# Inverse square roots through one ScalarE function with a shared Newton step, and reordered and reshaped VectorE work around the norms

A Trainium2 kernel in Tile, reviewed for correctness before it was run.

## The reference

~~~python
import jax, jax.numpy as jnp
from jax import lax
import numpy as np
D_MODEL = 2048
BATCH = 1
SEQ = 256
DEPTH = 1
DEC_BATCH = 8
DEC_SEQ = 4
PAST_LEN = 2048
PAGE_SIZE = 128
D_MIX = D_MODEL
D_CONV = D_MIX // 2
N_CONV_HEADS = 4
D_POOL = D_MIX - D_CONV
N_POOL_GROUPS = 4
POOL_GROUP_W = D_POOL // N_POOL_GROUPS
POOL_WINDOWS = (2, 4, 8, 16)
POOL_MAX = 16
CONV_W = 31
D_FF = 4 * D_MODEL
D_IN = 2 * D_CONV + D_POOL
EPS = 1e-6
kernel_name = "hymba_style_conformer_conv_multiscale_pool_decoder_step"
def rmsnorm(x, g):
    xf = x.astype(jnp.float32)
    y = xf * lax.rsqrt(jnp.mean(xf * xf, axis=-1, keepdims=True) + EPS)
    return (y * g.astype(jnp.float32)).astype(x.dtype)
def layernorm(x, g, b):
    xf = x.astype(jnp.float32)
    mu = jnp.mean(xf, axis=-1, keepdims=True)
    var = jnp.mean(jnp.square(xf - mu), axis=-1, keepdims=True)
    y = (xf - mu) * lax.rsqrt(var + EPS)
    return (y * g.astype(jnp.float32) + b.astype(jnp.float32)).astype(x.dtype)
def depthwise_causal_conv(u_ext, w, b):
    c = u_ext.shape[-1]
    y = lax.conv_general_dilated(
        u_ext, w[:, None, :].astype(u_ext.dtype), window_strides=(1,), padding="VALID",
        dimension_numbers=("NWC", "WIO", "NWC"), feature_group_count=c)
    return y + b
def multiscale_pool(z_ext, pos0):
    bsz, L, _ = z_ext.shape
    H = POOL_MAX - 1
    T = L - H
    zf = z_ext.astype(jnp.float32).reshape(bsz, L, N_POOL_GROUPS, POOL_GROUP_W)
    cs = jnp.concatenate([jnp.zeros_like(zf[:, :1]), jnp.cumsum(zf, axis=1)], axis=1)
    win = jnp.array(POOL_WINDOWS, dtype=jnp.int32)
    hi = H + 1 + jnp.arange(T, dtype=jnp.int32)
    lo = hi[:, None] - win[None, :]
    g_idx = jnp.arange(N_POOL_GROUPS)[None, :]
    s = cs[:, hi] - cs[:, lo, g_idx]
    pos = pos0 + jnp.arange(T, dtype=jnp.int32)
    cnt = jnp.minimum(win[None, :], pos[:, None] + 1).astype(jnp.float32)
    d = s / cnt[None, :, :, None] - zf[:, H:]
    return d.astype(z_ext.dtype)
def trunk_layer(x, hist_conv, hist_pool, pos0, norm1_g, w_in, b_in, conv_w, conv_b,
                ln_g, ln_b, pool_w, pool_scale, w_out, norm2_g, w_ff1, w_ff2):
    bsz, T, _ = x.shape
    h = rmsnorm(x, norm1_g)
    proj = jnp.einsum("btd,de->bte", h, w_in) + b_in
    a, gate, z = proj[..., :D_CONV], proj[..., D_CONV:2 * D_CONV], proj[..., 2 * D_CONV:]
    u = a * jax.nn.sigmoid(gate)
    u_ext = jnp.concatenate([hist_conv.astype(u.dtype), u], axis=1)
    c = jax.nn.silu(layernorm(depthwise_causal_conv(u_ext, conv_w, conv_b), ln_g, ln_b))
    z_ext = jnp.concatenate([hist_pool.astype(z.dtype), z], axis=1)
    d = multiscale_pool(z_ext, pos0)
    p = jnp.einsum("btgc,gce->btge", d, pool_w).reshape(bsz, T, D_POOL) * pool_scale
    mix = jnp.concatenate([c, p], axis=-1)
    x = x + jnp.einsum("btm,md->btd", mix, w_out)
    h2 = rmsnorm(x, norm2_g)
    f = jnp.square(jax.nn.relu(jnp.einsum("btd,df->btf", h2, w_ff1)))
    x = x + jnp.einsum("btf,fd->btd", f, w_ff2)
    return x, u_ext[:, -(CONV_W - 1):], z_ext[:, -(POOL_MAX - 1):]
def setup_inputs(seed: int = 0) -> dict:
    key = jax.random.key(seed)
    ks = jax.random.split(key, 20)
    n = jax.random.normal
    f32 = jnp.float32
    return {
        "x_prompt": n(ks[0], (BATCH, SEQ, D_MODEL), f32),
        "x_sample": n(ks[1], (DEC_BATCH, DEC_SEQ, D_MODEL), f32),
        "state_conv": 0.5 * n(ks[2], (DEPTH, DEC_BATCH, CONV_W - 1, D_CONV), f32),
        "state_pool": n(ks[3], (DEPTH, DEC_BATCH, POOL_MAX - 1, D_POOL), f32),
        "norm1_g": 1.0 + 0.02 * n(ks[4], (DEPTH, D_MODEL), f32),
        "w_in": n(ks[5], (DEPTH, D_MODEL, D_IN), f32) * D_MODEL ** -0.5,
        "b_in": 0.02 * n(ks[6], (DEPTH, D_IN), f32),
        "conv_w": n(ks[7], (DEPTH, CONV_W, D_CONV), f32) * CONV_W ** -0.5,
        "conv_b": 0.02 * n(ks[8], (DEPTH, D_CONV), f32),
        "ln_g": 1.0 + 0.02 * n(ks[9], (DEPTH, D_CONV), f32),
        "ln_b": 0.02 * n(ks[10], (DEPTH, D_CONV), f32),
        "pool_w": n(ks[11], (DEPTH, N_POOL_GROUPS, POOL_GROUP_W, POOL_GROUP_W), f32) * POOL_GROUP_W ** -0.5,
        "pool_scale": 1.0 + 0.1 * n(ks[12], (DEPTH, D_POOL), f32),
        "w_out": n(ks[13], (DEPTH, D_MIX, D_MODEL), f32) * D_MIX ** -0.5,
        "norm2_g": 1.0 + 0.02 * n(ks[14], (DEPTH, D_MODEL), f32),
        "w_ff1": n(ks[15], (DEPTH, D_MODEL, D_FF), f32) * D_MODEL ** -0.5,
        "w_ff2": n(ks[16], (DEPTH, D_FF, D_MODEL), f32) * D_FF ** -0.5,
        "norm_f": 1.0 + 0.02 * n(ks[17], (D_MODEL,), f32),
    }
def reference(x_prompt, x_sample, state_conv, state_pool, norm1_g, w_in, b_in, conv_w, conv_b,
              ln_g, ln_b, pool_w, pool_scale, w_out, norm2_g, w_ff1, w_ff2, norm_f):
    xp, xs = x_prompt, x_sample
    conv_p, pool_p, conv_s, pool_s = [], [], [], []
    zc = jnp.zeros((BATCH, CONV_W - 1, D_CONV), x_prompt.dtype)
    zp = jnp.zeros((BATCH, POOL_MAX - 1, D_POOL), x_prompt.dtype)
    for l in range(DEPTH):
        params = (norm1_g[l], w_in[l], b_in[l], conv_w[l], conv_b[l], ln_g[l], ln_b[l],
                  pool_w[l], pool_scale[l], w_out[l], norm2_g[l], w_ff1[l], w_ff2[l])
        xp, cp, pp = trunk_layer(xp, zc, zp, 0, *params)
        xs, cs_, ps_ = trunk_layer(xs, state_conv[l], state_pool[l], PAST_LEN, *params)
        conv_p.append(cp); pool_p.append(pp); conv_s.append(cs_); pool_s.append(ps_)
    y_prompt = rmsnorm(xp, norm_f)
    y_sample = rmsnorm(xs, norm_f)
    new_conv_prompt = jnp.stack(conv_p, axis=0)
    new_pool_prompt = jnp.stack(pool_p, axis=0)
    new_conv_sample = jnp.stack(conv_s, axis=0)
    new_pool_sample = jnp.stack(pool_s, axis=0)
    return (y_prompt, y_sample, new_conv_prompt, new_pool_prompt, new_conv_sample, new_pool_sample)
_drawn_inputs = setup_inputs
def setup_inputs(seed=0):
    import zlib
    import numpy as np
    out = dict(_drawn_inputs(seed))
    spreads = {}
    factors = {'conv_b': 3.792, 'ln_g': 6.448, 'ln_b': 7.948, 'norm2_g': 3.435, 'norm_f': 2.812}
    for name, (base, spread) in spreads.items():
        noise = np.random.default_rng([zlib.crc32(name.encode()), seed]).standard_normal(out[name].shape)
        drawn = base * np.exp(spread * noise) if base else spread * noise
        out[name] = __import__('jax').numpy.asarray(drawn.astype(out[name].dtype))
    for name, factor in factors.items():
        out[name] = (out[name] * factor).astype(out[name].dtype)
    return out
~~~

## The kernel before

This version passed the check below.

~~~python
import itertools
from contextlib import ExitStack, contextmanager, nullcontext
import concourse.bass as bass
import concourse.tile as tile
from concourse import mybir
from concourse._compat import with_exitstack
from concourse.masks import make_identity
F32 = mybir.dt.float32
F32R = mybir.dt.float32r
AF = mybir.ActivationFunctionType
ALU = mybir.AluOpType
AX = mybir.AxisListType
PSUM = bass.MemoryType.PSUM
P = 128
D = 2048
SEQ = 256
NB, NS = 8, 4
T = SEQ + NB * NS
TB = T // 3
DC = DP = 1024
DFF = 8192
CW = 31
CH = CW - 1
PH = 15
POOL_MAX = 16
EPS = 1e-6
KT = D // P
N8 = DC // P
WINDOWS = (2, 4, 8, 16)
FCH = 2048
US = CH + NS
UO = CH + SEQ
UL = UO + NB * US
ZS = PH + NS
ZO = PH + SEQ
ZL = ZO + NB * ZS
LATER = 1000000
GROUPS = (3, 2, 1, 0)
SEQUENCE = [(_s[0], int(_s[1])) for _s in "c0 c1 c2 c3 c4 p3 c5 p2 P3 c6 p1 P2 p0 P1 c7 P0".split()]
def weight_blocks():
    yield "pool_w", 0, (0, P)
    for kind, i in SEQUENCE:
        if kind != "P":
            cols = (i * P, DC + i * P) if kind == "c" else (2 * DC + 2 * i * P, 2 * DC + (2 * i + 1) * P)
            for r in range(0, D, 1024):
                yield "w_in", r, cols
    for r in (DC, 0):
        for c in range(0, D, 256):
            yield "w_out", r, (c, c + P)
    for ch in range(0, DFF, FCH):
        for c in range(ch, ch + FCH, 256):
            for r in range(0, D, 1024):
                yield "w_ff1", r, (c, c + P)
        for c in range(0, D, 256):
            for r in range(ch, ch + FCH, 1024):
                yield "w_ff2", r, (c, c + P)
TURN = "110100" * 4 + "01" * 6 + "1100" * 3
WAYS = {"c2": "GVGV", "c3": "GDGG", "c4": "GDGD", "p3": "GDDG", "c5": "GDGD", "c": "GGGV", "p": "GVVG", "w0": "VV", "w": "GG", "ff": "VV"}
VEC = (("norm1_g", 16), ("b_in", 24), ("conv_b", 8), ("ln_g", 8), ("ln_b", 8), ("pool_scale", 8), ("norm2_g", 16), ("norm_f", 16))
OFF, NV = {}, 0
for _k, _n in VEC:
    OFF[_k] = NV
    NV += _n
NG = VEC[0][1]
CWO = NV
NV += N8 * CW
@with_exitstack
def trunk_kernel(ctx: ExitStack, tc: tile.TileContext, io):
    nc = tc.nc
    const = ctx.enter_context(tc.tile_pool(name="const", bufs=1))
    rowp = ctx.enter_context(tc.tile_pool(name="rowp", bufs=2))
    wraw = ctx.enter_context(tc.tile_pool(name="wraw", bufs=6))
    wspl = ctx.enter_context(tc.tile_pool(name="wspl", bufs=5))
    actp = ctx.enter_context(tc.tile_pool(name="actp", bufs=8))
    tmpp = ctx.enter_context(tc.tile_pool(name="tmpp", bufs=8))
    prdp = ctx.enter_context(tc.tile_pool(name="prdp", bufs=2))
    acc = ctx.enter_context(tc.tile_pool(name="acc", bufs=2, space=PSUM))
    cvp = ctx.enter_context(tc.tile_pool(name="cvp", bufs=2, space=PSUM))
    msp = ctx.enter_context(tc.tile_pool(name="msp", bufs=1, space=PSUM))
    seen = {}
    def nm(s):
        seen[s] = seen.get(s, 0) + 1
        return f"{s}{seen[s]}"
    @contextmanager
    def later(by=LATER):
        tc.cur_priority += by
        yield
        tc.cur_priority -= by
    def row(name):
        return rowp.tile([P, T], F32, name=nm(name), tag="row")
    def rows(t):
        return t[:, 1:3, :], t[:, 0:4:3, :]
    def act2(name, **kw):
        return rows(actp.tile([P, 4, T], F32R, name=nm(name), **(kw or {"tag": "act"})))
    def tmp(name, n=T, tag="tmp", bufs=2):
        return tmpp.tile([P, n], F32, name=nm(name), tag=tag, bufs=bufs)
    def ms(name):
        return msp.tile([P, 2, 512], F32, name=nm(name), tag="ms")
    def f32(t):
        return t.bitcast(F32)
    def both(r):
        return r[:, None, :T].to_broadcast([P, 2, T])
    def windows(ap, n):
        (step, parts), (far, groups), (near, size) = ap.ap
        return bass.AP(ap.tensor, ap.offset, [[step, parts], [far, groups], [near, size - n + 1], [near, n]])
    def samples(ap, n):
        return ap.rearrange("p (b t) -> p b t", t=n)
    vec = const.tile([P, NV], F32, name="vec")
    xT = const.tile([P, KT, T], F32, name="xT")
    u_all = const.tile([P, N8, UL], F32, name="u_all")
    zp = ctx.enter_context(tc.tile_pool(name="zp", bufs=1))
    z_all = zp.tile([P, N8, ZL], F32, name="z_all", tag="z")
    def v(key, j):
        return vec[:, OFF[key] + j : OFF[key] + j + 1]
    def raw_tile():
        return wraw.tile([P, 4, 256], F32, name=nm("wr"), tag="wr")
    blocks = iter(range(5, io["w"].shape[0]))
    def load():
        src, raw = io["w"][next(blocks)], []
        for h in range(2):
            raw.append((raw_tile(), src[:, 4 * h : 4 * h + 4, :]))
            nc.sync.dma_start(*raw[-1])
        return raw
    def load_pool(g):
        raw, src = raw_tile(), io["w"][0]
        nc.sync.dma_start(raw[:, 0:2, :], src[:, 2 * g : 2 * g + 2, :])
        return raw
    raws = []
    def by_pair(t):
        return t[:].rearrange("p (i k) c -> p i k c", i=2)
    def first_weights(k, queue, blocks):
        src = io["w"][1 + k // 8 : 4 + k // 8 : 2].rearrange("b p k c -> p b k c")
        queue.dma_start(raws[k // 2][:, blocks], src[:, blocks, k % 8 : k % 8 + 2, :])
    def first_load(k):
        raws.append(by_pair(raw_tile()))
        nc.sync.dma_start(xT[:, k : k + 2, :], io["xT"][:, k : k + 2, :])
        if k:
            first_weights(k, nc.sync, slice(0, 2))
        else:
            first_weights(k, nc.scalar, slice(0, 1))
            first_weights(k, nc.sync, slice(1, 2))
    nc.sync.dma_start(vec[:, 0:NG], io["vec"][:, 0:NG])
    for k in range(0, 12, 2):
        first_load(k)
    ones = const.tile([P, P], F32, name="ones")
    nc.vector.memset(ones, 1.0 / DC)
    few = const.tile([P, 1], F32, name="few")
    def load_table(func, src):
        return nc.scalar.activation(few[: src.shape[0], :], src, func)
    load_table(AF.Sqrt, ones[:, 0:1])
    warm = ms("warm")
    for j in range(9):
        nc.tensor.matmul(warm[:, 0, 0:P], ones, ones, start=True, stop=True)
    ident = const.tile([TB, TB], F32, name="ident", padded_shape=[TB, TB + 40])
    make_identity(nc, ident)
    rcnt = const.tile([P, 2 * POOL_MAX - 3], F32, name="rcnt")
    for w in WINDOWS:
        for t in range(w - 1):
            nc.gpsimd.memset(rcnt[:, w - 2 + t : w - 1 + t], w / (t + 1))
    nc.gpsimd.memset(u_all[:, :, 0:CH], 0.0)
    means = const.tile([P, P], F32R, name="means")
    nc.vector.tensor_scalar(means, ones, DC / D, None, op0=ALU.mult)
    means_c = const.tile([P, P], F32R, name="means_c")
    nc.gpsimd.tensor_scalar(means_c, ones, 1.0, None, op0=ALU.mult)
    cst = const.tile([P, 48], F32, name="cst")
    eps, mean_d = cst[:, 0:1], cst[:, 1:2]
    nc.vector.memset(eps, EPS)
    nc.vector.memset(mean_d, 1.0 / D)
    def inverse_root(mean, root, y, out):
        nc.vector.reciprocal(y, root)
        nc.vector.scalar_tensor_tensor(out=root, in0=mean, scalar=EPS, in1=y, op0=ALU.add, op1=ALU.mult)
        nc.vector.scalar_tensor_tensor(out=root, in0=root, scalar=-0.5, in1=y, op0=ALU.mult, op1=ALU.mult)
        nc.vector.scalar_tensor_tensor(out=out, in0=root, scalar=1.5, in1=y, op0=ALU.add, op1=ALU.mult)
    def rsqrt_sums(parts, scale, after=None):
        pq = ms("pt")
        pt = pq[:, 0, :]
        for n, t in enumerate(parts):
            for j in range(3):
                last = mm(pt[:TB, j : j + 1], t[:, j * TB : (j + 1) * TB], ones[:, 0:1], start=n + j == 0, stop=n == len(parts) - 1 and j == 2)
        st = const.tile([TB, 12], F32, name=nm("st"))
        s = [st[:, 3 * j : 3 * j + 3] for j in range(4)]
        nc.vector.tensor_scalar(s[0], pt[:TB, 0:3], scale * DC, EPS, op0=ALU.mult, op1=ALU.add)
        nc.scalar.activation(s[1], s[0], AF.Sqrt)
        if after is not None:
            load_table(after, s[1][:, 0:1])
        nc.vector.reciprocal(s[2], s[1])
        nc.vector.tensor_tensor(s[3], s[2], s[2], op=ALU.mult)
        nc.vector.scalar_tensor_tensor(out=s[3], in0=s[3], scalar=-0.5, in1=s[0], op0=ALU.mult, op1=ALU.mult)
        nc.vector.scalar_tensor_tensor(out=s[2], in0=s[3], scalar=1.5, in1=s[2], op0=ALU.add, op1=ALU.mult)
        return s[2], pq[:, 1, :T], last
    def spread(sums):
        s, pr, _ = sums
        for j in range(3):
            last = mm(pr[:, j * TB : (j + 1) * TB], s[:, j : j + 1].to_broadcast([TB, P]), ident, start=j == 0, stop=j == 2)
        return pr, last
    turns = {}
    def split_part(raw, src, hi, lo, way):
        nc.scalar.copy(hi, raw)
        if way == "D":
            nc.scalar.activation(lo, f32(hi), AF.Copy, scale=-1.0)
            nc.gpsimd.dma_start(lo, src, accum_op=ALU.add)
        elif way == "V":
            nc.vector.tensor_tensor(lo, raw, f32(hi), op=ALU.subtract)
        else:
            for j in range(0, raw.shape[1], 2):
                nc.gpsimd.tensor_tensor(lo[:, j : j + 2, :], raw[:, j : j + 2, :], f32(hi[:, j : j + 2, :]), op=ALU.subtract)
    def spl():
        return [wspl.tile([P, 4, 256], F32R, name=nm("w" + part), tag="w" + part) for part in ("hi", "lo")]
    def columns(hi, lo, k, m):
        return hi[:, k, m * P : (m + 1) * P], lo[:, k, m * P : (m + 1) * P]
    def split(halves, stage="ff"):
        parts = []
        for raw, src in halves:
            turns[stage] = turns.get(stage, -1) + 1
            parts.append(spl())
            ways = WAYS.get(stage) or WAYS[stage[0]]
            split_part(raw, src, *parts[-1], ways[turns[stage] % len(ways)])
        return lambda k, m: columns(*parts[k // 4], k % 4, m)
    chain = []
    def mm(*args, **kw):
        with tc.issue_after(chain[-1]) if chain else nullcontext():
            last = nc.tensor.matmul(*args, **kw)
        if chain:
            chain[0] = last.ins
        return last
    def gemm(banks, rhs, m_outer=False, between={}, classes="", by_part=False):
        n = len(rhs)
        gets = ready.pop(0)
        todo, begins = [], {}
        if by_part:
            for k in range(0, n, 2):
                sets = [range(len(banks))] if k else [range(2), range(2, len(banks))]
                for last, ms_ in enumerate(sets, 1 - len(sets)):
                    for part, (w, x) in enumerate(((0, 0), (1, 0), (0, 1))):
                        if last == 0:
                            begins[len(todo)] = (k, None, k + 1)[part]
                        todo += [(k + (1 - d if x else d), m, w, x) for m in ms_ for d in range(2)]
        else:
            pairs = [(k, m) for k in range(0, n, 2) for m in range(len(banks))]
            if m_outer:
                pairs.sort(key=lambda km: km[1])
            for k, m in pairs:
                if m == 0:
                    begins[len(todo)] = k
                todo += [(k + d, m, w, x) for d, w, x in ((0, 0, 0), (1, 0, 0), (0, 1, 0), (1, 1, 0), (1, 0, 1), (0, 0, 1))]
        head = todo[: len(classes)]
        for j, c in enumerate(classes):
            todo[j] = next(p for p in head if (p[0] + p[3]) % 2 == int(c))
            head.remove(todo[j])
        ends = {m: [f(j for j, p in enumerate(todo) if p[1] == m) for f in (min, max)] for m in range(len(banks))}
        ahead = None
        for j, (k, m, w, x) in enumerate(todo):
            if begins.get(j) in between:
                ahead = between[begins[j]]()
            with tc.issue_after(ahead.ins) if ahead is not None and not chain else nullcontext():
                last = mm(banks[m][:, :T], gets[k // 8](k % 8, m)[w], rhs[k][x], start=j == ends[m][0], stop=j == ends[m][1])
        ready.extend(itertools.islice(weights, 1))
        return last.ins
    def bank2():
        return acc.tile([P, 2, 512], F32, name=nm("ac"), tag="ac")
    def each(bk):
        return [bk[:, m, :] for m in range(2)]
    def halves(x2):
        return [(x2[0][:, m, :], x2[1][:, m, :]) for m in range(2)]
    hx, firsts = [], []
    def first_split(k0):
        firsts.append([by_pair(t) for t in spl()])
        raw, hi, lo = raws[k0 // 2], *firsts[k0 // 2]
        blocks = [slice(i, i + 1) for i in range(2)] if k0 < 4 else [slice(0, 2)]
        hx.extend(halves(act2("hx")))
        nc.scalar.copy(hi[:, blocks[0]], raw[:, blocks[0]])
        for k in range(k0, k0 + 2):
            if k == 0:
                nc.vector.tensor_scalar(hx[k][0], xT[:, k, :], v("norm1_g", k), None, op0=ALU.mult)
            else:
                nc.scalar.activation(hx[k][0], xT[:, k, :], AF.Copy, scale=v("norm1_g", k))
        for b in blocks[1:]:
            nc.scalar.copy(hi[:, b], raw[:, b])
        for b in blocks:
            nc.vector.tensor_tensor(lo[:, b], raw[:, b], f32(hi[:, b]), op=ALU.subtract)
        for k in (k0 + 1, k0):
            hh, hl = hx[k]
            nc.vector.scalar_tensor_tensor(out=hl, in0=xT[:, k, :], scalar=v("norm1_g", k), in1=f32(hh), op0=ALU.mult, op1=ALU.subtract)
    for k in range(0, KT, 2):
        if k >= 12:
            first_load(k)
        first_split(k)
    nc.sync.dma_start(vec[:, NG:NV], io["vec"][:, NG:NV])
    korder = [2 * g + m for g in GROUPS for m in range(2)]
    def pool_weights(g):
        raw, (hi, lo) = load_pool(g), spl()
        split_part(raw[:, 0:2, :], None, hi[:, 0:2, :], lo[:, 0:2, :], "V")
        return lambda k, m: columns(hi, lo, k, m)
    def weight_groups():
        yield [lambda k, m, h=h: [t[:, m // 2, k % 2, m % 2 * P : (m % 2 + 1) * P] for t in firsts[4 * h + k // 2]] for h in range(2)]
        for kind, i in SEQUENCE[2:]:
            yield [pool_weights(i)] if kind == "P" else [split(load(), f"{kind}{i}") for _ in range(2)]
        for j in range(8):
            get = split(load(), f"w{j}")
            yield [lambda k, m, get=get: get(korder[k], m)]
        for _ in range(8):
            yield [split(load())]
        for _ in range(2 * DFF // 256):
            yield [split(load()) for _ in range(2)]
    weights = weight_groups()
    ready = [next(weights)]
    scratch = z_all[:].rearrange("p k t -> p (k t)")[:, 0 : 5 * 2 * T].rearrange("p (n k t) -> p n k t", n=5, t=T)
    tot = [scratch[:, 0], scratch[:, 1]]
    def squares():
        nc.scalar.copy(scratch[:, :, :, 0:1], f32(firsts[2][0])[:, 1, 1, 0:10].rearrange("p (n k t) -> p n k t", n=5, t=1))
        for q in range(8):
            xq = xT[:, 2 * q : 2 * q + 2, :]
            a = q // 4
            dst = scratch[:, 2 + q % 3] if q % 4 else tot[a]
            nc.scalar.activation(dst, xq, AF.Square)
            if q % 4:
                nc.vector.tensor_tensor(tot[a], tot[a], dst, op=ALU.add)
        nc.vector.tensor_tensor(tot[0], tot[0], tot[1], op=ALU.add)
        nc.vector.tensor_tensor(tot[0][:, 0, :], tot[0][:, 0, :], tot[0][:, 1, :], op=ALU.add)
        return [tot[0][:, 0, :]]
    rb = row("rb")
    cs, pcs = [], []
    sum_c = tmpp.tile([P, 2, T], F32, name="sum_c", tag="ag2", bufs=2)
    def history(i):
        nc.sync.dma_start(u_all[:, i, UO:UL], io["hist_c"][:, i, :])
    def conv_products(i, **kw):
        history(i)
        banks = each(bank2())
        gemm(banks, hx, **kw)
        return banks
    def conv_pair(i, banks):
        up = u_all[:, i, 0:UO]
        us = samples(u_all[:, i, UO:UL], US)
        ta, gate = [b[:, :T] for b in banks]
        for b in (gate, ta):
            nc.vector.tensor_tensor(b, b, rb, op=ALU.mult)
        tg = tmpp.tile([P, 2, T], F32, name=nm("tg"), tag="ag", bufs=2)[:, 0, :]
        nc.scalar.activation(tg, gate, AF.Sigmoid, bias=v("b_in", 8 + i))
        for out, a, b in ((up[:, CH:UO], ta[:, :SEQ], tg[:, :SEQ]), (us[:, :, CH:US], samples(ta[:, SEQ:T], NS), samples(tg[:, SEQ:T], NS))):
            nc.vector.scalar_tensor_tensor(out=out, in0=a, scalar=v("b_in", i), in1=b, op0=ALU.add, op1=ALU.mult)
        if i % 2 == 0:
            cs.append(actp.tile([P, 2, T], F32, name=nm("c"), tag="c", bufs=4))
        c = cs[i // 2][:, i % 2, :]
        with later():
            if i % 2 == 0:
                pcs.append(cvp.tile([P, 2, SEQ], F32, name=nm("pc"), tag="cv"))
            pc = pcs[i // 2][:, i % 2, :]
            cwv = vec[:, CWO + i * CW : CWO + (i + 1) * CW]
            nc.scalar.activation(pc, up[:, 0:SEQ], AF.Identity, bias=v("conv_b", i), scale=cwv[:, 0:1])
            for w in range(1, CW):
                dst = pc if w < CW - 1 else c[:, 0:SEQ]
                nc.vector.scalar_tensor_tensor(out=dst, in0=up[:, w : w + SEQ], scalar=cwv[:, w : w + 1], in1=pc, op0=ALU.mult, op1=ALU.add)
            prd = prdp.tile([P, NB, NS, CW + 1], F32, name=nm("prd"), tag="prd")
            nc.scalar.activation(prd[:, :, :, CW], ones[:, 0 : NB * NS].rearrange("p (b t) -> p b t", t=NS), AF.Identity, bias=v("conv_b", i), scale=0.0)
            nc.gpsimd.tensor_tensor(prd[:, :, :, 0:CW], windows(us, CW), cwv[:, None, None, :].to_broadcast([P, NB, NS, CW]), op=ALU.mult)
            cso = c[:, SEQ:T]
            nc.vector.tensor_reduce(samples(cso, NS), prd, axis=AX.X, op=ALU.add)
            if i % 2 and 1 < i < N8 - 1:
                for m in range(2):
                    nc.gpsimd.tensor_tensor(sum_c[:, m, :], (cs[0] if i == 3 else sum_c)[:, m, :], cs[i // 2][:, m, :], op=ALU.add)
            if i == N8 - 2:
                for part in (sum_c[:, 1, :], c):
                    nc.gpsimd.tensor_tensor(sum_c[:, 0, :], sum_c[:, 0, :], part, op=ALU.add)
    dd = {}
    def pool_group(g):
        nc.sync.dma_start(z_all[:, 2 * g : 2 * g + 2, ZO:ZL], io["hist_p"][:, 2 * g : 2 * g + 2, :])
        bk = bank2()
        gemm(each(bk), hx)
        z = z_all[:, 2 * g : 2 * g + 2, :]
        tz = tmpp.tile([P, 2, T], F32, name=nm("tz"), tag="ag", bufs=2)
        nc.vector.tensor_tensor(tz, bk[:, :, :T], both(rb), op=ALU.mult)
        for m in range(2):
            b_in = v("b_in", 16 + 2 * g + m)
            nc.scalar.activation(z[:, m, PH:ZO], tz[:, m, 0:SEQ], AF.Identity, bias=b_in)
            nc.scalar.activation(samples(z[:, m, ZO:ZL], ZS)[:, :, PH:ZS], samples(tz[:, m, SEQ:T], NS), AF.Identity, bias=b_in)
        s, w = z, 1
        while w < WINDOWS[g]:
            s2 = tmpp.tile([P, 2, ZL], F32, name=nm("s"), tag="s", bufs=2)
            for m in range(2):
                nc.gpsimd.tensor_tensor(s2[:, m, 2 * w - 1 :], s[:, m, 2 * w - 1 :], s[:, m, w - 1 : ZL - w], op=ALU.add)
            s, w = s2, 2 * w
        d = tmpp.tile([P, 2, T], F32, name=nm("d"), tag="ag2", bufs=2)
        first_sums = s[:, :, PH : PH + w - 1]
        nc.gpsimd.tensor_tensor(first_sums, first_sums, rcnt[:, None, w - 2 : 2 * w - 3].to_broadcast([P, 2, w - 1]), op=ALU.mult)
        nc.vector.scalar_tensor_tensor(out=d[:, :, 0:SEQ], in0=s[:, :, PH:ZO], scalar=1.0 / w, in1=z[:, :, PH:ZO], op0=ALU.mult, op1=ALU.subtract)
        news = [x[:, :, ZO:ZL].rearrange("p m (b t) -> p m b t", t=ZS)[:, :, :, PH:] for x in (s, z)]
        nc.gpsimd.tensor_scalar(news[0], news[0], 1.0 / w, None, op0=ALU.mult)
        nc.gpsimd.tensor_tensor(d[:, :, SEQ:T].rearrange("p m (b t) -> p m b t", t=NS), news[0], news[1], op=ALU.subtract)
        dh, dl = act2("dx", tag="p", bufs=4)
        nc.scalar.copy(dh, d)
        nc.vector.tensor_tensor(dl, d, f32(dh), op=ALU.subtract)
        dd[g] = dh, dl
    mixp = {}
    def pool_products(g):
        bk = ms("pp")
        gemm(each(bk), halves(dd[g]))
        for m, (mh, ml) in enumerate(halves(dd[g])):
            i = 2 * g + m
            nc.scalar.activation(mh, bk[:, m, :T], AF.Copy, scale=v("pool_scale", i))
            nc.vector.scalar_tensor_tensor(out=ml, in0=bk[:, m, :T], scalar=v("pool_scale", i), in1=f32(mh), op0=ALU.mult, op1=ALU.subtract)
            mixp[i] = (mh, ml)
    for i in range(2):
        history(i)
    diag = []
    pair0 = each(bank2())
    pair1 = [cvp.tile([P, 512], F32, name=nm("ac"), tag="cv") for m in range(2)]
    def first_sums():
        diag.append(rsqrt_sums(squares(), 1.0 / D, AF.Sigmoid))
        return diag[0][2]
    def first_rows():
        pr, last = spread(diag[0])
        nc.scalar.copy(rb, pr)
        return last
    chain.append(gemm(pair0 + pair1, hx, between={15: first_sums}, classes="01" * 18 + TURN, by_part=True))
    third = conv_products(2, between={2: first_rows}, classes="01" * 9 + TURN)
    nc.gpsimd.memset(z_all[:, :, 0:PH], 0.0)
    conv_pair(0, pair0)
    conv_pair(1, pair1)
    conv_pair(2, third)
    for kind, i in SEQUENCE[3:]:
        if (kind, i) == ("P", 1):
            chain.clear()
        if kind == "c":
            conv_pair(i, conv_products(i, classes=TURN if i == 5 else ""))
        elif kind == "p":
            pool_group(i)
        else:
            pool_products(i)
    load_table(AF.Sqrt, f32(mixp[1][0])[:, 0:1])
    with later(2 * LATER):
        nc.sync.dma_start(io["u_out"], u_all[:, :, UO - CH : UL])
        nc.sync.dma_start(io["z_out"], z_all[:, :, ZO - PH : ZL])
    norm = {}
    hm = actp.tile([P, 4, T], F32R, name="hm", tag="act")
    for (hi, lo), part, eng in (((1, 0), sum_c[:, 0, :], nc.gpsimd), ((3, 2), cs[-1][:, 1, :], nc.vector)):
        nc.scalar.copy(hm[:, hi, :], part)
        eng.tensor_tensor(hm[:, lo, :], part, f32(hm[:, hi, :]), op=ALU.subtract)
    def products(bank, parts):
        for j, part in enumerate(parts):
            last = mm(bank, means_c, part, start=j == 0, stop=j == len(parts) - 1)
        return last
    def ln_mean():
        norm["mean"] = ms("pmean")[:, 0, :T]
        return products(norm["mean"], [hm[:, j, :] for j in (1, 0, 3, 2)])
    def ln_sums():
        with later(-LATER):
            ssc = None
            for c in cs:
                nc.vector.tensor_tensor(c, c, norm["mean"][:, None, :].to_broadcast([P, 2, T]), op=ALU.subtract)
                q = tmpp.tile([P, 2, T], F32, name=nm("q2"), tag="ag" if ssc is None else "ag2", bufs=2)
                nc.scalar.activation(q, c, AF.Square)
                if ssc is None:
                    ssc = q
                else:
                    nc.vector.tensor_tensor(ssc, ssc, q, op=ALU.add)
            nc.vector.tensor_tensor(ssc[:, 0, :], ssc[:, 0, :], ssc[:, 1, :], op=ALU.add)
            hs = actp.tile([P, 4, T], F32R, name="hs", tag="act")
            hi, lo = hs[:, 1, :], hs[:, 0, :]
            nc.scalar.copy(hi, ssc[:, 0, :])
            nc.vector.tensor_tensor(lo, ssc[:, 0, :], f32(hi), op=ALU.subtract)
            bk, rl = ms("pt"), row("rl")
            mean, root = bk[:, 0, :T], bk[:, 1, :T]
            last = products(mean, [hi, lo])
            nc.scalar.activation(root, mean, AF.Sqrt, bias=eps)
            load_table(AF.Silu, root[:, 0:1])
            inverse_root(mean, root, rl, root)
            norm["rows"] = root
        return last
    BETWEEN = {5: {4: ln_mean}, 6: {6: ln_sums}}
    behind = nullcontext()
    for g in range(8):
        bk = bank2()
        with behind:
            last = gemm(each(bk), [mixp[k] for k in korder], between=BETWEEN.get(g, {}), classes=TURN if g == 2 else "")
        behind = tc.issue_after(last) if g > 3 else nullcontext()
        x2 = xT[:, 2 * g : 2 * g + 2, :]
        nc.vector.tensor_tensor(x2, x2, bk[:, :, :T], op=ALU.add)
    mixc = []
    for j, c in enumerate(cs):
        with later(-LATER):
            n = tmpp.tile([P, 2, T], F32, name=nm("n"), tag="ag", bufs=2)
            nc.vector.tensor_tensor(n, c, norm["rows"][:, None, :].to_broadcast([P, 2, T]), op=ALU.mult)
            for m in range(2):
                i = 2 * j + m
                nc.scalar.activation(n[:, m, :], n[:, m, :], AF.Silu, bias=v("ln_b", i), scale=v("ln_g", i))
            mh, ml = act2("mx")
            nc.scalar.copy(mh, n)
            nc.vector.tensor_tensor(ml, n, f32(mh), op=ALU.subtract)
        mixc += halves((mh, ml))
    x1 = []
    ss2 = row("ss2")
    last = None
    for g in range(8):
        bk = bank2()
        last = gemm(each(bk), mixc, classes=TURN if g == 2 else "")
        x2 = xT[:, 2 * g : 2 * g + 2, :]
        nc.vector.tensor_tensor(x2, x2, bk[:, :, :T], op=ALU.add)
        if g < 4:
            a2 = halves(act2("ax", tag="p", bufs=4))
        elif g < 6:
            if g == 4:
                ax45 = zp.tile([P, N8 * ZL], F32R, name="ax45", tag="z")
                ax45 = ax45[:, 32 : 32 + 8 * T].rearrange("p (g r t) -> p g r t", g=2, r=4)
            a2 = halves(rows(ax45[:, g - 4]))
        else:
            a2 = []
            for m in range(2):
                t2 = actp.tile([P, 2, T], F32R, name=nm("ax"), tag="c", bufs=4)
                a2.append((t2[:, 1 - m, :], t2[:, m, :]))
        for m, (ah, al) in enumerate(a2):
            k = 2 * g + m
            xk = xT[:, k, :]
            nc.scalar.activation(ah, xk, AF.Copy, scale=v("norm2_g", k))
            nc.vector.scalar_tensor_tensor(out=al, in0=xk, scalar=v("norm2_g", k), in1=f32(ah), op0=ALU.mult, op1=ALU.subtract)
            x1.append((ah, al))
            if k == 0:
                nc.scalar.activation(ss2, xk, AF.Square)
            else:
                q2 = tmp("q")
                nc.scalar.activation(q2, xk, AF.Square)
                nc.gpsimd.tensor_tensor(ss2, ss2, q2, op=ALU.add)
    rows2 = []
    def second_rows():
        hl = actp.tile([P, 4, T], F32R, name="hl", tag="act")
        hi, lo = hl[:, 1, :], hl[:, 0, :]
        nc.scalar.copy(hi, ss2)
        nc.vector.tensor_tensor(lo, ss2, f32(hi), op=ALU.subtract)
        bk, r2 = ms("mean2"), row("r2")
        mean, root = bk[:, 0, :T], bk[:, 1, :T]
        mm(mean, means, hi, start=True, stop=False)
        last = mm(mean, means, lo, start=False, stop=True)
        nc.scalar.activation(root, mean, AF.Sqrt, bias=eps)
        inverse_root(mean, root, r2, r2)
        rows2.append(r2)
        return last
    for ch in range(DFF // FCH):
        fx, done = [], []
        for g in range(FCH // 256):
            bk = bank2()
            gemm(each(bk), x1, between={2: second_rows} if ch == 0 and g == 1 else {}, classes="01" * 6 + TURN if ch == 0 and g == 1 else "")
            if ch == 0 and g == 2:
                chain.clear()
            done.append(bk)
            if ch or g:
                for bk in done:
                    t = tmpp.tile([P, 2, T], F32, name=nm("t"), tag="ag", bufs=2)
                    nc.vector.scalar_tensor_tensor(out=t, in0=bk[:, :, :T], scalar=0.0, in1=both(rows2[0]), op0=ALU.max, op1=ALU.mult)
                    f = tmpp.tile([P, 2, T], F32, name=nm("f"), tag="ag2", bufs=2)
                    nc.scalar.activation(f, t, AF.Square)
                    fh, fl = act2("fx")
                    nc.scalar.copy(fh, f)
                    nc.vector.tensor_tensor(fl, f, f32(fh), op=ALU.subtract)
                    fx += halves((fh, fl))
                done = []
        last = ch == DFF // FCH - 1
        for g in range(8):
            bk = bank2()
            banks = each(bk)
            if last and g == 7:
                banks[1] = bank2()[:, 1, :]
            gemm(banks, fx, m_outer=last and g == 7)
            for m in range(2):
                k = 2 * g + m
                xk = xT[:, k, :]
                if last:
                    nc.vector.tensor_tensor(xk, xk, banks[m][:, :T], op=ALU.add)
                    if k == 0:
                        ssf = row("ssf")
                        nc.scalar.activation(ssf, xk, AF.Square)
                    else:
                        qf = tmp("q")
                        nc.scalar.activation(qf, xk, AF.Square)
                        if k < KT - 1:
                            nc.vector.tensor_tensor(ssf, ssf, qf, op=ALU.add)
                    nc.scalar.activation(xk, xk, AF.Copy, scale=v("norm_f", k))
                elif m:
                    x2 = xT[:, 2 * g : 2 * g + 2, :]
                    nc.vector.tensor_tensor(x2, x2, bk[:, :, :T], op=ALU.add)
    ends, again = ms("ends"), cvp.tile([P, 512], F32, name="again", tag="cv")[:, :T]
    sums_f, rows_f = ends[:TB, 0, 0:3], ends[:, 1, :T]
    idle = cvp.tile([P, 512], F32, name="idle", tag="cv")
    for n, (part, busy) in enumerate(((ssf, 3), (qf, 4))):
        for j in range(3):
            last = nc.tensor.matmul(sums_f[:, j : j + 1], part[:, j * TB : (j + 1) * TB], mean_d[:, 0:1], start=n + j == 0, stop=n == 1 and j == 2)
        with tc.issue_after(last.ins):
            for j in range(busy):
                nc.tensor.matmul(idle[:, 0:P], ones, ones, start=True, stop=True)
    root, first, s_f = [cst[:TB, 2 + 3 * j : 5 + 3 * j] for j in range(3)]
    nc.scalar.activation(root, sums_f, AF.Sqrt, bias=eps[:TB, :])
    inverse_root(sums_f, root, first, s_f)
    for spread_f in (rows_f, again):
        for j in range(3):
            nc.tensor.matmul(spread_f[:, j * TB : (j + 1) * TB], s_f[:, j : j + 1].to_broadcast([TB, P]), ident, start=j == 0, stop=j == 2)
    rf = row("rf")
    queues = (nc.sync, nc.scalar)
    def finish(eng, r, pieces):
        for j, (k0, n) in enumerate(pieces):
            xk = xT[:, k0 : k0 + n, :]
            eng.tensor_tensor(xk, xk, r[:, None, :].to_broadcast([P, n, T]), op=ALU.mult)
            queues[j % 2].dma_start(io["yT"][:, k0 : k0 + n, :], xk)
    finish(nc.vector, rows_f, ((0, 1), (1, 1), (2, 2), (4, 2), (6, 3), (9, 3)))
    nc.scalar.copy(rf, again)
    finish(nc.gpsimd, rf, [(k, 1) for k in range(12, KT)])
def kernel(**inputs):
    import numpy as np
    import concourse.bacc as _bacc
    import concourse.tile as _tile
    from concourse import mybir as _mybir
    from concourse.bass_utils import run_bass_kernel_spmd as _run
    a = {k: np.asarray(x) for k, x in inputs.items()}
    def cols(x):
        return x.reshape(-1, P).T
    def history(x, room):
        h = x.shape[1]
        x = np.pad(x, ((0, 0), (0, NS), (0, 0))).reshape(NB, room, N8, P)
        return x.transpose(3, 2, 0, 1).reshape(P, N8, NB * room)
    def block(name, row, cols):
        w = a[name].reshape(-1, a[name].shape[-1])[row : row + 1024]
        w = np.concatenate([w[:, c : c + P] for c in cols], axis=1)
        return w.reshape(8, P, 256).transpose(1, 0, 2)
    conv_w = a["conv_w"][0].reshape(CW, N8, P).transpose(2, 1, 0).reshape(P, N8 * CW)
    x = np.concatenate([a["x_prompt"].reshape(SEQ, D), a["x_sample"].reshape(NB * NS, D)])
    arrays = {
        "vec": np.concatenate([cols(a[k].reshape(-1)) for k, _ in VEC] + [conv_w], axis=1),
        "xT": x.T.reshape(KT, P, T).transpose(1, 0, 2),
        "hist_c": history(a["state_conv"][0], US),
        "hist_p": history(a["state_pool"][0], ZS),
        "w": np.stack([block(*b) for b in weight_blocks()]),
    }
    arrays = {f"in_{k}": np.ascontiguousarray(x) for k, x in arrays.items()}
    outs = {"yT": (P, KT, T), "u_out": (P, N8, UL - UO + CH), "z_out": (P, N8, ZL - ZO + PH)}
    nc = _bacc.Bacc("TRN2", target_bir_lowering=False, num_devices=1)
    io = {k[3:]: nc.dram_tensor(k, x.shape, _mybir.dt.from_np(x.dtype), kind="ExternalInput").ap() for k, x in arrays.items()}
    for k, shape in outs.items():
        io[k] = nc.dram_tensor(f"out_{k}", shape, F32, kind="ExternalOutput").ap()
    with _tile.TileContext(nc, schedule_with_timeline_sim=True) as tc:
        trunk_kernel(tc, io)
    r = _run(nc, [arrays], core_ids=[0]).results[0]
    y = r["out_yT"].transpose(1, 0, 2).reshape(D, T).T
    def state(x, h):
        x = x.transpose(2, 1, 0).reshape(-1, N8 * P)
        return x[None, None, :h], x[h:].reshape(1, NB, h + NS, N8 * P)[:, :, NS:]
    cp, cs = state(r["out_u_out"], CH)
    pp, ps = state(r["out_z_out"], PH)
    return tuple(np.ascontiguousarray(o) for o in (y[:SEQ].reshape(1, SEQ, D), y[SEQ:].reshape(NB, NS, D), cp, pp, cs, ps))
~~~

## The change

The change replaces each square root and reciprocal pair with one `Abs_reciprocal_sqrt` activation, followed by a single shared Newton step in `inverse_root` that all four norms use. `load_table` now evaluates its function at a constant, so that a table can be preloaded without depending on the source's value. Several VectorE adds and subtracts in the layer norm become `scalar_tensor_tensor`. The first weight remainders are queued behind the first scaled activation, and the warm-up gets four more matmuls.

~~~diff
--- before.py
+++ after.py
@@ -145,12 +145,12 @@
     ones = const.tile([P, P], F32, name="ones")
     nc.vector.memset(ones, 1.0 / DC)
     few = const.tile([P, 1], F32, name="few")
     def load_table(func, src):
-        return nc.scalar.activation(few[: src.shape[0], :], src, func)
-    load_table(AF.Sqrt, ones[:, 0:1])
+        return nc.scalar.activation(few[: src.shape[0], :], src, func, bias=ones[: src.shape[0], 0:1], scale=0.0)
+    load_table(AF.Abs_reciprocal_sqrt, ones[:, 0:1])
     warm = ms("warm")
-    for j in range(9):
+    for j in range(13):
         nc.tensor.matmul(warm[:, 0, 0:P], ones, ones, start=True, stop=True)
     ident = const.tile([TB, TB], F32, name="ident", padded_shape=[TB, TB + 40])
     make_identity(nc, ident)
     rcnt = const.tile([P, 2 * POOL_MAX - 3], F32, name="rcnt")
@@ -165,29 +165,24 @@
     cst = const.tile([P, 48], F32, name="cst")
     eps, mean_d = cst[:, 0:1], cst[:, 1:2]
     nc.vector.memset(eps, EPS)
     nc.vector.memset(mean_d, 1.0 / D)
-    def inverse_root(mean, root, y, out):
-        nc.vector.reciprocal(y, root)
-        nc.vector.scalar_tensor_tensor(out=root, in0=mean, scalar=EPS, in1=y, op0=ALU.add, op1=ALU.mult)
-        nc.vector.scalar_tensor_tensor(out=root, in0=root, scalar=-0.5, in1=y, op0=ALU.mult, op1=ALU.mult)
-        nc.vector.scalar_tensor_tensor(out=out, in0=root, scalar=1.5, in1=y, op0=ALU.add, op1=ALU.mult)
-    def rsqrt_sums(parts, scale, after=None):
+    def inverse_root(mean, y, t, out, after=None):
+        nc.scalar.activation(y, mean, AF.Abs_reciprocal_sqrt, bias=eps[: y.shape[0], :])
+        if after is not None:
+            load_table(after, y[:, 0:1])
+        nc.vector.scalar_tensor_tensor(out=t, in0=mean, scalar=EPS, in1=y, op0=ALU.add, op1=ALU.mult)
+        nc.vector.scalar_tensor_tensor(out=t, in0=t, scalar=-0.5, in1=y, op0=ALU.mult, op1=ALU.mult)
+        nc.vector.scalar_tensor_tensor(out=out, in0=t, scalar=1.5, in1=y, op0=ALU.add, op1=ALU.mult)
+    def rsqrt_sums(parts, column, after=None):
         pq = ms("pt")
-        pt = pq[:, 0, :]
+        pt = pq[:TB, 0, 0:3]
         for n, t in enumerate(parts):
             for j in range(3):
-                last = mm(pt[:TB, j : j + 1], t[:, j * TB : (j + 1) * TB], ones[:, 0:1], start=n + j == 0, stop=n == len(parts) - 1 and j == 2)
-        st = const.tile([TB, 12], F32, name=nm("st"))
-        s = [st[:, 3 * j : 3 * j + 3] for j in range(4)]
-        nc.vector.tensor_scalar(s[0], pt[:TB, 0:3], scale * DC, EPS, op0=ALU.mult, op1=ALU.add)
-        nc.scalar.activation(s[1], s[0], AF.Sqrt)
-        if after is not None:
-            load_table(after, s[1][:, 0:1])
-        nc.vector.reciprocal(s[2], s[1])
-        nc.vector.tensor_tensor(s[3], s[2], s[2], op=ALU.mult)
-        nc.vector.scalar_tensor_tensor(out=s[3], in0=s[3], scalar=-0.5, in1=s[0], op0=ALU.mult, op1=ALU.mult)
-        nc.vector.scalar_tensor_tensor(out=s[2], in0=s[3], scalar=1.5, in1=s[2], op0=ALU.add, op1=ALU.mult)
+                last = mm(pt[:, j : j + 1], t[:, j * TB : (j + 1) * TB], column, start=n + j == 0, stop=n == len(parts) - 1 and j == 2)
+        st = const.tile([TB, 9], F32, name=nm("st"))
+        s = [st[:, 3 * j : 3 * j + 3] for j in range(3)]
+        inverse_root(pt, *s, after=after)
         return s[2], pq[:, 1, :T], last
     def spread(sums):
         s, pr, _ = sums
         for j in range(3):
@@ -270,15 +265,16 @@
         hx.extend(halves(act2("hx")))
         nc.scalar.copy(hi[:, blocks[0]], raw[:, blocks[0]])
         for k in range(k0, k0 + 2):
             if k == 0:
-                nc.vector.tensor_scalar(hx[k][0], xT[:, k, :], v("norm1_g", k), None, op0=ALU.mult)
+                first = nc.vector.tensor_scalar(hx[k][0], xT[:, k, :], v("norm1_g", k), None, op0=ALU.mult)
             else:
                 nc.scalar.activation(hx[k][0], xT[:, k, :], AF.Copy, scale=v("norm1_g", k))
         for b in blocks[1:]:
             nc.scalar.copy(hi[:, b], raw[:, b])
         for b in blocks:
-            nc.vector.tensor_tensor(lo[:, b], raw[:, b], f32(hi[:, b]), op=ALU.subtract)
+            with tc.issue_after(first.ins) if k0 == 0 else nullcontext():
+                nc.vector.tensor_tensor(lo[:, b], raw[:, b], f32(hi[:, b]), op=ALU.subtract)
         for k in (k0 + 1, k0):
             hh, hl = hx[k]
             nc.vector.scalar_tensor_tensor(out=hl, in0=xT[:, k, :], scalar=v("norm1_g", k), in1=f32(hh), op0=ALU.mult, op1=ALU.subtract)
     for k in range(0, KT, 2):
@@ -404,9 +400,9 @@
     diag = []
     pair0 = each(bank2())
     pair1 = [cvp.tile([P, 512], F32, name=nm("ac"), tag="cv") for m in range(2)]
     def first_sums():
-        diag.append(rsqrt_sums(squares(), 1.0 / D, AF.Sigmoid))
+        diag.append(rsqrt_sums(squares(), mean_d, AF.Sigmoid))
         return diag[0][2]
     def first_rows():
         pr, last = spread(diag[0])
         nc.scalar.copy(rb, pr)
@@ -425,17 +421,22 @@
         elif kind == "p":
             pool_group(i)
         else:
             pool_products(i)
-    load_table(AF.Sqrt, f32(mixp[1][0])[:, 0:1])
+    load_table(AF.Abs_reciprocal_sqrt, f32(mixp[1][0])[:, 0:1])
     with later(2 * LATER):
         nc.sync.dma_start(io["u_out"], u_all[:, :, UO - CH : UL])
         nc.sync.dma_start(io["z_out"], z_all[:, :, ZO - PH : ZL])
     norm = {}
+    def low_part(eng, lo, part, hi):
+        nc.scalar.copy(hi, part)
+        if eng is nc.vector:
+            eng.scalar_tensor_tensor(out=lo, in0=part, scalar=1.0, in1=f32(hi), op0=ALU.mult, op1=ALU.subtract)
+        else:
+            eng.tensor_tensor(lo, part, f32(hi), op=ALU.subtract)
     hm = actp.tile([P, 4, T], F32R, name="hm", tag="act")
-    for (hi, lo), part, eng in (((1, 0), sum_c[:, 0, :], nc.gpsimd), ((3, 2), cs[-1][:, 1, :], nc.vector)):
-        nc.scalar.copy(hm[:, hi, :], part)
-        eng.tensor_tensor(hm[:, lo, :], part, f32(hm[:, hi, :]), op=ALU.subtract)
+    low_part(nc.gpsimd, hm[:, 0, :], sum_c[:, 0, :], hm[:, 1, :])
+    low_part(nc.vector, hm[:, 2, :], cs[-1][:, 1, :], hm[:, 3, :])
     def products(bank, parts):
         for j, part in enumerate(parts):
             last = mm(bank, means_c, part, start=j == 0, stop=j == len(parts) - 1)
         return last
@@ -451,21 +452,16 @@
                 nc.scalar.activation(q, c, AF.Square)
                 if ssc is None:
                     ssc = q
                 else:
-                    nc.vector.tensor_tensor(ssc, ssc, q, op=ALU.add)
-            nc.vector.tensor_tensor(ssc[:, 0, :], ssc[:, 0, :], ssc[:, 1, :], op=ALU.add)
+                    nc.vector.scalar_tensor_tensor(out=ssc, in0=ssc, scalar=1.0, in1=q, op0=ALU.mult, op1=ALU.add)
+            nc.vector.scalar_tensor_tensor(out=ssc[:, 0, :], in0=ssc[:, 0, :], scalar=1.0, in1=ssc[:, 1, :], op0=ALU.mult, op1=ALU.add)
             hs = actp.tile([P, 4, T], F32R, name="hs", tag="act")
-            hi, lo = hs[:, 1, :], hs[:, 0, :]
-            nc.scalar.copy(hi, ssc[:, 0, :])
-            nc.vector.tensor_tensor(lo, ssc[:, 0, :], f32(hi), op=ALU.subtract)
+            low_part(nc.vector, hs[:, 0, :], ssc[:, 0, :], hs[:, 1, :])
             bk, rl = ms("pt"), row("rl")
-            mean, root = bk[:, 0, :T], bk[:, 1, :T]
-            last = products(mean, [hi, lo])
-            nc.scalar.activation(root, mean, AF.Sqrt, bias=eps)
-            load_table(AF.Silu, root[:, 0:1])
-            inverse_root(mean, root, rl, root)
-            norm["rows"] = root
+            last = products(bk[:, 0, :T], [hs[:, 1, :], hs[:, 0, :]])
+            norm["rows"] = bk[:, 1, :T]
+            inverse_root(bk[:, 0, :T], rl, norm["rows"], norm["rows"], after=AF.Silu)
         return last
     BETWEEN = {5: {4: ln_mean}, 6: {6: ln_sums}}
     behind = nullcontext()
     for g in range(8):
@@ -484,9 +480,9 @@
                 i = 2 * j + m
                 nc.scalar.activation(n[:, m, :], n[:, m, :], AF.Silu, bias=v("ln_b", i), scale=v("ln_g", i))
             mh, ml = act2("mx")
             nc.scalar.copy(mh, n)
-            nc.vector.tensor_tensor(ml, n, f32(mh), op=ALU.subtract)
+            nc.vector.scalar_tensor_tensor(out=ml, in0=n, scalar=1.0, in1=f32(mh), op0=ALU.mult, op1=ALU.subtract)
         mixc += halves((mh, ml))
     x1 = []
     ss2 = row("ss2")
     last = None
@@ -528,10 +524,9 @@
         bk, r2 = ms("mean2"), row("r2")
         mean, root = bk[:, 0, :T], bk[:, 1, :T]
         mm(mean, means, hi, start=True, stop=False)
         last = mm(mean, means, lo, start=False, stop=True)
-        nc.scalar.activation(root, mean, AF.Sqrt, bias=eps)
-        inverse_root(mean, root, r2, r2)
+        inverse_root(mean, r2, root, r2)
         rows2.append(r2)
         return last
     for ch in range(DFF // FCH):
         fx, done = [], []
@@ -585,9 +580,8 @@
         with tc.issue_after(last.ins):
             for j in range(busy):
                 nc.tensor.matmul(idle[:, 0:P], ones, ones, start=True, stop=True)
     root, first, s_f = [cst[:TB, 2 + 3 * j : 5 + 3 * j] for j in range(3)]
-    nc.scalar.activation(root, sums_f, AF.Sqrt, bias=eps[:TB, :])
     inverse_root(sums_f, root, first, s_f)
     for spread_f in (rows_f, again):
         for j in range(3):
             nc.tensor.matmul(spread_f[:, j * TB : (j + 1) * TB], s_f[:, j : j + 1].to_broadcast([TB, P]), ident, start=j == 0, stop=j == 2)
~~~

## The check

The check is the build for the chip, then a run in the instruction-level simulator with its race detector on. The run must end, and the outputs must be finite and agree with the reference within bounds. The ways it can end:

A. it passes
B. a data race: two accesses to the same memory (SBUF, PSUM or DRAM) that nothing orders, a PSUM bank conflict among them
C. a semaphore race: a wait that different increments can meet, or an increment or clear that is not ordered with a wait and can change what the wait sees
D. deadlock or hang: instructions wait on each other for ever, whether the build finds the cycle, the simulator stops, or the run times out
E. NaN or inf turns up in an output or on the way
F. wrong values: finite, but they differ from the reference by more than the check allows
G. a read of memory that was never written or still holds another tile's data, or an access out of bounds
H. the build refuses the kernel: no space, an operand or instruction that the hardware rules do not allow, or a check of the builder such as low-precision accumulation
I. the chip stops the program with an error

## The review, before the run

**Function availability.** `AF.Abs_reciprocal_sqrt` appears nowhere in the old kernel. The Trainium skill's ScalarE page lists `Rsqrt` and `Reciprocal` as enum members with accuracy trouble, and does not mention this one. If the builder or the table sets lack it, the build fails. No line of the kernel closes this question, so it deserves the least trust.

**Numerics of `inverse_root`.** With x = mean + EPS and y ≈ x^-1/2, the three VectorE lines form t = x·y, t = -0.5·t·y, and out = (t + 1.5)·y. That is the Newton step y(1.5 - 0.5·x·y²). A relative error of 1e-4 in y falls to about 1.5e-8 before fp32 rounding. The bias `eps[: y.shape[0], :]` equals the EPS that the VectorE line adds. `rl` and `r2` are tiles rather than slices, but `split_part` already reads `raw.shape[1]` on a tile.

**Four call sites.**
- `rsqrt_sums`: `pt` is PSUM `[96, 3]`; `s[0..2]` are three disjoint slices of the `[TB, 9]` tile. The old scaling was 1/DC, then `scale * DC` with scale 1/D, giving sum/D. The new column `mean_d` holds 1/D directly, so the result is the same. EPS now comes from the bias and the Newton line.
- Layer norm: y = `rl` in SBUF, while t and out are bank 1 of `bk` and mean is bank 0. Each VectorE line has one PSUM input, because `in1` is always `rl`.
- `second_rows`: y and out are both `r2`. The last line reads `in1=y` and writes it elementwise in place, as the old call did.
- Final norm: `root`, `first`, `s_f` are `cst[:TB]` columns 2–4, 5–7 and 8–10. They are disjoint from `eps` and `mean_d`.

**Ordering and banks.** ScalarE reads mean and VectorE reads mean afterwards. The first VectorE line needs y, which ScalarE writes, so a data dependency separates the two readers of that bank. `load_table(after, y[:, 0:1])` only reads y beside VectorE reads. In `second_rows`, where y is overwritten, no `after` is passed. `spread` writes bank 1 of `pq` from `s[2]`, so it follows the chain.

**`load_table`.** Scale 0.0 with bias 1/1024 gives 32 for the inverse root, so there is no infinity from zero. All sources are written and finite: `ones`, `y`, and `mixp[1][0]` through `f32`. `ones[: src.shape[0], 0:1]` matches 96 or 128 partitions. `few` is never read.

**Slots.** Row tiles keep the order rb, rl, ss2, r2, ssf, rf over two buffers. `rl` is now first written by ScalarE instead of VectorE, in the same place. The `ms` tag has one buffer and sees the same sequence of tiles. `st` shrinks from 12 to 9 columns. Extra warm matmuls rewrite the same region on one engine, each with `start=True`.

**`issue_after(first.ins)`.** `first` is assigned at k = 0 and the expression is evaluated only for `k0 == 0`, so there is no unbound name. Both instructions are on VectorE and the edge agrees with code order. The `tensor_scalar` needs only `xT` chunk 0 and `norm1_g`, neither of which depends on the remainders, so there is no cycle.

**`low_part`.** The arguments are (eng, lo, part, hi). The calls use lo 0 and hi 1, then lo 2 and hi 3, matching the old (1, 0) and (3, 2). `hs` keeps hi at 1 and lo at 0, and `products` takes both. If `eng is nc.vector` were ever false, the fallback computes the same difference.

**`scalar_tensor_tensor` forms.** 1.0·ssc + q and 1.0·part - hi equal the old results exactly. Float32r outputs of this instruction already occur in `first_split`. Both SBUF inputs start at partition 0.

**Activation tables.** The new function, sigmoid and silu need few sets, well below eight, and the loads are inserted by the build.

Chances: A 0.88, B 0.01, C 0.005, D 0.015, E 0.01, F 0.025, G 0.01, H 0.04, I 0.005.

Forecast: A

## The result

The version passed the check.

## An earlier try

An earlier version of this change was refused by the build:

~~~text
AssertionError: scalar_tensor_tensor: in0 and in1 cannot both be in PSUM; an instruction reads at most one non-scalar input from PSUM (copy one to SBUF first)
  line 535, in trunk_kernel: gemm(each(bk), x1, between={2: second_rows} if ch == 0 and g == 1 else {}, classes="01" * 6 + TURN if ch == 0 and g == 1 else "")
  line 249, in gemm: ahead = between[begins[j]]()
  line 528, in second_rows: inverse_root(mean, root, r2, r2)
  line 173, in inverse_root: nc.vector.scalar_tensor_tensor(out=t, in0=mean, scalar=EPS, in1=y, op0=ALU.add, op1=ALU.mult)
~~~

From that version to this one:

~~~diff
--- before.py
+++ after.py
@@ -460,7 +460,7 @@
             bk, rl = ms("pt"), row("rl")
             last = products(bk[:, 0, :T], [hs[:, 1, :], hs[:, 0, :]])
             norm["rows"] = bk[:, 1, :T]
-            inverse_root(bk[:, 0, :T], tmp("root"), rl, norm["rows"], after=AF.Silu)
+            inverse_root(bk[:, 0, :T], rl, norm["rows"], norm["rows"], after=AF.Silu)
         return last
     BETWEEN = {5: {4: ln_mean}, 6: {6: ln_sums}}
     behind = nullcontext()
@@ -525,7 +525,7 @@
         mean, root = bk[:, 0, :T], bk[:, 1, :T]
         mm(mean, means, hi, start=True, stop=False)
         last = mm(mean, means, lo, start=False, stop=True)
-        inverse_root(mean, root, r2, r2)
+        inverse_root(mean, r2, root, r2)
         rows2.append(r2)
         return last
     for ch in range(DFF // FCH):
~~~

## Why

The pass rests mostly on operand placement in `inverse_root`, which now takes `(mean, y, t, out)` instead of `(mean, root, y, out)`.

**One PSUM input per VectorE instruction.** `mean` lies in PSUM at every call, and the first line reads it together with `y`: `out=t, in0=mean, scalar=EPS, in1=y`. So `y` must lie in SBUF.

- `rsqrt_sums`: `y` is a slice of `st`, in SBUF.
- Layer norm: `y` is `rl`, a row tile. `t` and `out` are bank 1 of `bk`.
- `second_rows`: `inverse_root(mean, r2, root, r2)` gives `y` = `r2` in SBUF and `t` = `root` in PSUM.
- Final norm: `root` is a slice of `cst`, in SBUF.

In the second and third lines the inputs are `t` and `y`, so at most `t` is in PSUM.

The earlier try decides this point. It kept the old argument text `inverse_root(mean, root, r2, r2)`, which under the new signature made `root`, bank 1 of `bk`, the `y`. The build stopped with "in0 and in1 cannot both be in PSUM". The trace names `second_rows`, so the calls before it in code order had got past that assertion, the layer norm with `tmp("root")` as `y` included. That call was also rewritten, and the error shown did not require it.

Had the builder let the pair through, the Trainium skill's PSUM page says the second such input reads as zeros with no error. Then `t` would be 0 and the result 1.5·y (not run).

**Two readers of the mean bank.** ScalarE reads `mean` to write `y`, and the first VectorE line reads both. The dependency on `y` orders the two engines. `load_table(after, y[:, 0:1])` may run beside the VectorE lines, but in both calls that pass `after` the `y` is in SBUF, so it touches no PSUM bank.

**In-place output.** In `second_rows` the last line reads `in1=y` and writes `out`, both `r2`. The passing old kernel did the same with `r2` as `y` and `out`.

**Numbers.** The three lines form y(1.5 − 0.5·(mean + EPS)·y²), and the bias `eps[: y.shape[0], :]` is the same EPS. For the first norm, `mean_d` holds 1/D, so the matmul delivers sum/D directly. Keeping `ones[:, 0:1]` would have doubled the mean, since DC is half of D, and shrunk the row factors by about √2 (not run). `pt` is narrowed to `pq[:TB, 0, 0:3]`, which matches the 96 by 3 slices of `st`.

**Table preload.** `scale=0.0` with a bias of 1/DC evaluates the function at 1/1024. The old form would have taken the inverse root of column 0 of `mixp[1][0]`, which is exactly zero, because at token 0 the zero history makes the window mean equal to `z`. By the function's definition that would put an infinity in `few` (not run).

**Queueing.** `first` is assigned at `k == 0`, and `issue_after(first.ins)` runs only for `k0 == 0`. Both instructions are on VectorE and the edge follows code order, so no cycle arises.

**Not settled.** The build and simulator accept `Abs_reciprocal_sqrt`, but no run shows its error before the Newton step. No timing is shown, so the gain from the `scalar_tensor_tensor` forms, the 13 warm-up matmuls and the added edge is unknown.

## On a chip

A simulator pass does not show how accurate the chip's table for `Abs_reciprocal_sqrt` is. The Trainium skill's ScalarE page warns of accuracy issues for `Rsqrt` and `Reciprocal` and does not mention this function; from the code, the Newton step reduces a relative error e to about 1.5·e², so a moderate error would be harmless and a gross one would not.

## The review in hindsight

The forecast was right. The step that mattered most was going through `inverse_root` call by call, and for the layer norm the sentence "Each VectorE line has one PSUM input, because `in1` is always `rl`." That is the rule the earlier try broke.

There is one real gap. The PSUM count was written out for the layer norm only. For `second_rows`, the call where the earlier try was refused, the review says "y and out are both `r2`" and there treats only the in-place write. The facts given were enough to close it: `r2` comes from `row("r2")`, an SBUF tile, so the pair `mean` and `y` has one PSUM member, and `root` as `t` meets only `r2` afterwards.

The place named as least trusted, the availability of `AF.Abs_reciprocal_sqrt`, was reasonable, since no line of the kernel settled it. The run closed it for the build and the simulator.

## What to carry to other kernels

When a helper's parameters change roles, go through every call again, including those whose text did not change, and write down for each operand whether it lies in SBUF or PSUM. A VectorE instruction may take at most one tensor input from PSUM; the builder refuses a second here, and by the PSUM page cited above trn2 itself would read it as zeros without an error. Here a value that ScalarE writes and VectorE then reads beside a PSUM mean had to live in SBUF, while the intermediate could stay in PSUM.
